# Routing the expert tokens through the overflow pass: overflow flag threshold and the rank tables of the two expert passes

A Trainium2 kernel in raw Bass, reviewed for correctness before it was run.

## The reference

~~~python
import jax, jax.numpy as jnp
from jax import lax
import numpy as np
D_MODEL = 1024
BATCH = 1
SEQ = 256
DEPTH = 2
ROPE_THETA = 10000.0
Q_BLOCK = 128
NORM_EPS = 1e-6
SUBLN_EPS = 1e-5
DA_HEAD_DIM = 64
DA_V_DIM = 2 * DA_HEAD_DIM
DA_WIDTH = D_MODEL // 2
DA_HEADS = DA_WIDTH // DA_V_DIM
MLA_V_DIM = 128
MLA_WIDTH = D_MODEL - DA_WIDTH
MLA_HEADS = MLA_WIDTH // MLA_V_DIM
MLA_Q_RANK = D_MODEL // 4
MLA_KV_RANK = D_MODEL // 8
MLA_NOPE_DIM = 64
MLA_ROPE_DIM = 32
MLA_QK_DIM = MLA_NOPE_DIM + MLA_ROPE_DIM
MIX_WIDTH = DA_WIDTH + MLA_WIDTH
IN_SIZES = (
    DA_HEADS * 2 * DA_HEAD_DIM,
    DA_HEADS * 2 * DA_HEAD_DIM,
    DA_HEADS * DA_V_DIM,
    MLA_Q_RANK,
    MLA_KV_RANK,
    MLA_ROPE_DIM,
)
IN_COLS = sum(IN_SIZES)
IN_SPLITS = [int(v) for v in np.cumsum(IN_SIZES)[:-1]]
FF_DENSE = 2816
N_EXPERTS = 8
TOP_K = 2
FF_EXPERT = (7 * D_MODEL) // 2
N_DENSE = (DEPTH + 1) // 2
N_MOE = DEPTH // 2
kernel_name = "hybrid_diffattn_mla_moe_encoder"
def rmsnorm(x, g, eps=NORM_EPS):
    xf = x.astype(jnp.float32)
    y = xf * lax.rsqrt(jnp.mean(xf * xf, axis=-1, keepdims=True) + eps)
    return (y * g.astype(jnp.float32)).astype(x.dtype)
def rope_tables(positions, dim):
    inv = 1.0 / (ROPE_THETA ** (jnp.arange(0, dim, 2, dtype=jnp.float32) / dim))
    ang = positions.astype(jnp.float32)[..., None] * inv
    return jnp.cos(ang), jnp.sin(ang)
def apply_rope(x, cos, sin):
    extra = x.ndim - 3
    shp = cos.shape[:2] + (1,) * extra + cos.shape[-1:]
    c, s = cos.reshape(shp), sin.reshape(shp)
    xf = x.astype(jnp.float32)
    half = x.shape[-1] // 2
    x1, x2 = xf[..., :half], xf[..., half:]
    return jnp.concatenate([x1 * c - x2 * s, x1 * s + x2 * c], axis=-1).astype(x.dtype)
def map_query_blocks(fn, q):
    b, s = q.shape[:2]
    nb = s // Q_BLOCK
    qb = jnp.moveaxis(q.reshape((b, nb, Q_BLOCK) + q.shape[2:]), 1, 0)
    out = lax.map(fn, qb)
    out = jnp.moveaxis(out, 0, 1)
    return out.reshape((b, s) + out.shape[3:])
def diff_attention(q, k, v, lam):
    scale = DA_HEAD_DIM ** -0.5
    kf = k.astype(jnp.float32)
    vf = v.astype(jnp.float32)
    def block(qb):
        s = jnp.einsum('bqhcd,bkhcd->bhcqk', qb.astype(jnp.float32), kf) * scale
        p = jax.nn.softmax(s, axis=-1)
        w = p[:, :, 0] - lam * p[:, :, 1]
        return jnp.einsum('bhqk,bkhd->bqhd', w, vf)
    return map_query_blocks(block, q)
def softmax_attention(q, k, v, scale):
    kf = k.astype(jnp.float32)
    vf = v.astype(jnp.float32)
    def block(qb):
        s = jnp.einsum('bqhd,bkhd->bhqk', qb.astype(jnp.float32), kf) * scale
        p = jax.nn.softmax(s, axis=-1)
        return jnp.einsum('bhqk,bkhd->bqhd', p, vf)
    return map_query_blocks(block, q)
def swiglu(h, w_gate, w_up, w_down):
    return (jax.nn.silu(h @ w_gate) * (h @ w_up)) @ w_down
def moe_swiglu(h, router, w_gate, w_up, w_down):
    b, s, d = h.shape
    t = h.reshape(b * s, d)
    logits = (t @ router).astype(jnp.float32)
    top_v, top_i = lax.top_k(logits, TOP_K)
    gates = jax.nn.softmax(top_v, axis=-1)
    combine = jnp.sum(jax.nn.one_hot(top_i, N_EXPERTS, dtype=jnp.float32)
                      * gates[..., None], axis=1)
    y = jnp.zeros((b * s, d), jnp.float32)
    for e in range(N_EXPERTS):
        ye = swiglu(t, w_gate[e], w_up[e], w_down[e]).astype(jnp.float32)
        y = y + combine[:, e:e + 1] * ye
    return y.reshape(b, s, d).astype(h.dtype)
def setup_inputs(seed: int = 0) -> dict:
    key = jax.random.key(seed)
    ks = jax.random.split(key, 24)
    f32 = jnp.float32
    def nrm(k, shape, fan_in):
        return jax.random.normal(k, shape, f32) * (fan_in ** -0.5)
    def gain(k, shape):
        return 1.0 + 0.01 * jax.random.normal(k, shape, f32)
    return {
        "x": jax.random.normal(ks[0], (BATCH, SEQ, D_MODEL), f32),
        "positions": jnp.tile(jnp.arange(SEQ, dtype=jnp.int32)[None, :], (BATCH, 1)),
        "w_in": nrm(ks[1], (DEPTH, D_MODEL, IN_COLS), D_MODEL),
        "w_out": nrm(ks[2], (DEPTH, MIX_WIDTH, D_MODEL), MIX_WIDTH),
        "norm_mix": gain(ks[3], (DEPTH, D_MODEL)),
        "norm_ffn": gain(ks[4], (DEPTH, D_MODEL)),
        "da_lambda_q1": 0.1 * jax.random.normal(ks[5], (DEPTH, DA_HEAD_DIM), f32),
        "da_lambda_k1": 0.1 * jax.random.normal(ks[6], (DEPTH, DA_HEAD_DIM), f32),
        "da_lambda_q2": 0.1 * jax.random.normal(ks[7], (DEPTH, DA_HEAD_DIM), f32),
        "da_lambda_k2": 0.1 * jax.random.normal(ks[8], (DEPTH, DA_HEAD_DIM), f32),
        "da_subln": gain(ks[9], (DEPTH, DA_V_DIM)),
        "mla_q_norm": gain(ks[10], (DEPTH, MLA_Q_RANK)),
        "mla_w_uq": nrm(ks[11], (DEPTH, MLA_Q_RANK, MLA_HEADS * MLA_QK_DIM), MLA_Q_RANK),
        "mla_kv_norm": gain(ks[12], (DEPTH, MLA_KV_RANK)),
        "mla_w_ukv": nrm(ks[13], (DEPTH, MLA_KV_RANK, MLA_HEADS * (MLA_NOPE_DIM + MLA_V_DIM)), MLA_KV_RANK),
        "ffn_w_gate": nrm(ks[14], (N_DENSE, D_MODEL, FF_DENSE), D_MODEL),
        "ffn_w_up": nrm(ks[15], (N_DENSE, D_MODEL, FF_DENSE), D_MODEL),
        "ffn_w_down": nrm(ks[16], (N_DENSE, FF_DENSE, D_MODEL), FF_DENSE),
        "moe_router": nrm(ks[17], (N_MOE, D_MODEL, N_EXPERTS), D_MODEL),
        "moe_w_gate": nrm(ks[18], (N_MOE, N_EXPERTS, D_MODEL, FF_EXPERT), D_MODEL),
        "moe_w_up": nrm(ks[19], (N_MOE, N_EXPERTS, D_MODEL, FF_EXPERT), D_MODEL),
        "moe_w_down": nrm(ks[20], (N_MOE, N_EXPERTS, FF_EXPERT, D_MODEL), FF_EXPERT),
        "norm_final": gain(ks[21], (D_MODEL,)),
    }
def reference(x, positions, w_in, w_out, norm_mix, norm_ffn,
              da_lambda_q1, da_lambda_k1, da_lambda_q2, da_lambda_k2, da_subln,
              mla_q_norm, mla_w_uq, mla_kv_norm, mla_w_ukv,
              ffn_w_gate, ffn_w_up, ffn_w_down,
              moe_router, moe_w_gate, moe_w_up, moe_w_down, norm_final):
    b, s, _ = x.shape
    cos_da, sin_da = rope_tables(positions, DA_HEAD_DIM)
    cos_ml, sin_ml = rope_tables(positions, MLA_ROPE_DIM)
    for l in range(DEPTH):
        h = rmsnorm(x, norm_mix[l])
        proj = h @ w_in[l]
        da_q, da_k, da_v, c_q, c_kv, k_rope = jnp.split(proj, IN_SPLITS, axis=-1)
        da_q = apply_rope(da_q.reshape(b, s, DA_HEADS, 2, DA_HEAD_DIM), cos_da, sin_da)
        da_k = apply_rope(da_k.reshape(b, s, DA_HEADS, 2, DA_HEAD_DIM), cos_da, sin_da)
        da_v = da_v.reshape(b, s, DA_HEADS, DA_V_DIM)
        lambda_init = 0.8 - 0.6 * float(np.exp(-0.3 * l))
        lam = (jnp.exp(jnp.sum(da_lambda_q1[l].astype(jnp.float32) * da_lambda_k1[l].astype(jnp.float32)))
               - jnp.exp(jnp.sum(da_lambda_q2[l].astype(jnp.float32) * da_lambda_k2[l].astype(jnp.float32)))
               + lambda_init)
        o_da = diff_attention(da_q, da_k, da_v, lam)
        o_da = rmsnorm(o_da, da_subln[l], SUBLN_EPS) * (1.0 - lambda_init)
        o_da = o_da.reshape(b, s, DA_WIDTH).astype(x.dtype)
        q = (rmsnorm(c_q, mla_q_norm[l]) @ mla_w_uq[l]).reshape(b, s, MLA_HEADS, MLA_QK_DIM)
        q = jnp.concatenate([q[..., :MLA_NOPE_DIM],
                             apply_rope(q[..., MLA_NOPE_DIM:], cos_ml, sin_ml)], axis=-1)
        kv = (rmsnorm(c_kv, mla_kv_norm[l]) @ mla_w_ukv[l]).reshape(
            b, s, MLA_HEADS, MLA_NOPE_DIM + MLA_V_DIM)
        k_nope, v_ml = kv[..., :MLA_NOPE_DIM], kv[..., MLA_NOPE_DIM:]
        k_pe = apply_rope(k_rope[:, :, None, :], cos_ml, sin_ml)
        k = jnp.concatenate([k_nope, jnp.broadcast_to(k_pe, (b, s, MLA_HEADS, MLA_ROPE_DIM))], axis=-1)
        o_ml = softmax_attention(q, k, v_ml, MLA_QK_DIM ** -0.5)
        o_ml = o_ml.reshape(b, s, MLA_WIDTH).astype(x.dtype)
        x = x + jnp.concatenate([o_da, o_ml], axis=-1) @ w_out[l]
        h = rmsnorm(x, norm_ffn[l])
        if l % 2 == 0:
            i = l // 2
            x = x + swiglu(h, ffn_w_gate[i], ffn_w_up[i], ffn_w_down[i])
        else:
            i = l // 2
            x = x + moe_swiglu(h, moe_router[i], moe_w_gate[i], moe_w_up[i], moe_w_down[i])
    return rmsnorm(x, norm_final)
_drawn_inputs = setup_inputs
def setup_inputs(seed=0):
    import zlib
    import numpy as np
    out = dict(_drawn_inputs(seed))
    spreads = {}
    factors = {'norm_ffn': 6.272,
     'da_subln': 4.694,
     'mla_q_norm': 8.0,
     'mla_kv_norm': 8.0,
     'norm_final': 5.486}
    for name, (base, spread) in spreads.items():
        noise = np.random.default_rng([zlib.crc32(name.encode()), seed]).standard_normal(out[name].shape)
        drawn = base * np.exp(spread * noise) if base else spread * noise
        out[name] = __import__('jax').numpy.asarray(drawn.astype(out[name].dtype))
    for name, factor in factors.items():
        out[name] = (out[name] * factor).astype(out[name].dtype)
    return out
~~~

## The kernel before

This version passed the check below.

Parts that the change does not touch are left out, as marked.

~~~python
from contextlib import ExitStack
import numpy as np
import concourse.bass as bass
from concourse import mybir
P = 128
D = 1024
S = 256
TOKS = S // P
KC = D // P
DEPTH = 2
NORM_EPS, SUBLN_EPS = 1e-6, 1e-5
DA_HEADS, DA_DIM, DA_V = 4, 64, 128
DA_COLS = DA_HEADS * 2 * DA_DIM
HALF = DA_DIM // 2
ML_HEADS, NOPE, ROPE, ML_V = 4, 64, 32, 128
ML_QK = NOPE + ROPE
Q_RANK, KV_RANK = 256, 128
ML_Q_COLS = ML_HEADS * ML_QK
KV_HEAD = NOPE + ML_V
KV_COLS = ML_HEADS * KV_HEAD
REST = Q_RANK + KV_RANK + ROPE
IN_COLS = 3 * DA_COLS + REST
FREQS = HALF + ROPE // 2
FF_DENSE, FF_EXPERT = 2816, 3584
EXPERTS = 8
FB = 512
DENSE_STEPS = -(-FF_DENSE // FB)
DENSE_LAST = FF_DENSE - (DENSE_STEPS - 1) * FB
STEPS = FF_EXPERT // FB
UNIT = 1024
TILE_UNITS = 4
SLOTS = 3
RING = 6
AHEAD = 5
LAYER_UNITS = (4 + 2) * TILE_UNITS
DENSE_UNITS = 2 * TILE_UNITS * DENSE_STEPS + TILE_UNITS * (DENSE_STEPS - 1) + DENSE_LAST // P
DENSE_TILES = 3 * DENSE_STEPS
STEP_UNITS, STEP_TILES = 3 * TILE_UNITS, 3
EXPERT_UNITS, EXPERT_TILES = STEPS * STEP_UNITS, STEPS * STEP_TILES
LAYER_TILES = 6
UNIT0 = (0, LAYER_UNITS + DENSE_UNITS)
TILE0 = (0, LAYER_TILES + DENSE_TILES)
MOE_UNIT, MOE_TILE = UNIT0[1] + LAYER_UNITS, TILE0[1] + LAYER_TILES
DENSE_UNIT, DENSE_TILE = LAYER_UNITS, LAYER_TILES
SHORT_TILE = DENSE_TILE + DENSE_TILES - 1
SHORT_BY = TILE_UNITS - DENSE_LAST // P
assert STEP_UNITS % RING == 0 and STEP_TILES % SLOTS == 0
JOBS = 12
DA_JOBS = DA_HEADS * TOKS
TWO_PI = 2 * np.pi
_C1 = float(np.float32(np.round(TWO_PI * 2**7) / 2**7))
_C2 = float(np.float32(np.round((TWO_PI - _C1) * 2**19) / 2**19))
_C3 = float(np.float32(TWO_PI - _C1 - _C2))
PI_DOWN = 3.1415925
NORM_PARTS, HEAD_PARTS = 4, 2
LAYER_PARTS = 2 * NORM_PARTS + HEAD_PARTS
IN_TILES = ((3 * DA_COLS, REST), (0, DA_COLS), (DA_COLS, DA_COLS), (2 * DA_COLS, DA_COLS))
def parts_before(norm):
    return norm // 2 * LAYER_PARTS + norm % 2 * (NORM_PARTS + HEAD_PARTS)
def lambda_init(layer):
    return 0.8 - 0.6 * float(np.exp(-0.3 * layer))
def rope_freqs():
    f = [1.0 / (np.float32(10000.0) ** (np.arange(0, d, 2, dtype=np.float32) / np.float32(d))) for d in (DA_DIM, ROPE)]
    return np.concatenate(f).astype(np.float32)[None, :]
class Place:
    def __init__(self, unit, tile, e=None, fb=None):
        self.unit, self.tile, self.e, self.fb = unit, tile, e, fb
    def plus(self, units, tiles):
        return Place(self.unit + units, self.tile + tiles, self.e, self.fb)
    def _dyn(self, n, per_expert, per_step):
        for reg, per in ((self.e, per_expert), (self.fb, per_step)):
            if reg is not None:
                n = reg * per + n
        return n
# ... lines 75 to 86 left out
def encoder(nc, x_in, positions, w_in, w_out, norm_mix, norm_ffn, lq1, lk1, lq2, lk2, da_subln, mla_q_norm, mla_w_uq,
# ... lines 88 to 90 left out
    ALU, ACT, AX = mybir.AluOpType, mybir.ActivationFunctionType, mybir.AxisListType
    with ExitStack() as ctx:
        def sb(name, shape, dt=F32):
            return ctx.enter_context(nc.sbuf_tensor(name, shape, dt))
        def sem(name):
            return ctx.enter_context(nc.semaphore(name))
# ... lines 97 to 112 left out
        ARENA = 13184
# ... lines 114 to 195 left out
        share = sb("share", [P, TOKS, EXPERTS + 1])
        rank = [sb(f"rank{i}", [P, TOKS, EXPERTS + 1]) for i in range(2)]
        most = sb("most", [P, 1])
        over = sb("over", [P, 1])
        over_i = sb("over_i", [P, 1], I32)
        pick = sb("pick", [P, TOKS, P], F32R)
        psum = ctx.enter_context(nc.psum_tensor("psum", [P, 8, 512], F32))
# ... lines 203 to 258 left out
        def _(sp):
# ... lines 260 to 316 left out
            attention(1)
            def experts(unit0, tile0):
                with sp.Fori(0, EXPERTS) as e:
                    first = Place(unit0, tile0, e=e)
# ... lines 321 to 327 left out
                    load(Place(unit0 + 8 + STEP_UNITS * (STEPS - 1), tile0 + 2 + STEP_TILES * (STEPS - 1), e=e), 0,
                         mdown_v[e, STEPS - 1], FB // P * D)
            experts(MOE_UNIT, MOE_TILE)
            load_gain(4)
            sp.wait_ge(flag_ready, 1)
            some_over = sp.value_load(over_i[0:1, 0:1], min_val=0, max_val=1)
            with sp.If(some_over == 1):
                experts(MOE_UNIT + EXPERTS * EXPERT_UNITS, MOE_TILE + EXPERTS * EXPERT_TILES)
            for t in range(TOKS):
                sp.wait_ge(h_ready, parts_before(4) + 2 * (t + 1))
# ... lines 338 to 340 left out
        def _(pool):
# ... lines 342 to 347 left out
            pool.affine_select(out=ident[:, :], in_=ident[:, :], compare_op=ALU.not_equal, fill=1.0, base=0,
                               pattern=[[-1, P]], channel_multiplier=1).then_inc(consts, 1)
            pool.affine_select(out=before[:, :], in_=before[:, :], compare_op=ALU.is_gt, fill=0.0, base=0,
                               pattern=[[1, P]], channel_multiplier=-1).then_inc(consts, 1)
            pool.iota(slot_no[:, :], pattern=[[1, P]], base=0, channel_multiplier=0,
                      allow_small_or_imprecise_dtypes=True).then_inc(consts, 1)
            pool.iota(expert_no[:, :, :], pattern=[[0, TOKS], [1, EXPERTS]], base=-EXPERTS, channel_multiplier=0,
                      allow_small_or_imprecise_dtypes=True).then_inc(consts, 1)
            for tab in (mask, share, rank[0], rank[1]):
                pool.memset(tab[:, :, EXPERTS:EXPERTS + 1], 0.0).then_inc(consts, 1)
        CONSTS = 11
        @block.scalar
        def _(sc):
# ... lines 361 to 522 left out
            sc.activation(rs["e"][:, :], rs["d"][:, :], ACT.Exp).then_inc(router_exp, 1)
            def experts(unit0, tile0, fb0, tok0, e0):
                def gather_hi(e):
                    for g in range(2):
# ... lines 527 to 539 left out
                def steps(e, reg):
                    step = Place(unit0 + 8, tile0 + 2, e=reg)
                    if reg is None:
                        step = step.plus(e * EXPERT_UNITS, e * EXPERT_TILES)
                    high(step, range(0, 9))
# ... lines 545 to 564 left out
                with sc.Fori(0, EXPERTS - 1) as e:
# ... lines 566 to 571 left out
                    step0(e + 1, nxt, range(1, 8))
                tail = steps(EXPERTS - 1, None)
                high(tail, [3])
                y_out(tail.plus(4, 1))
            experts(MOE_UNIT, MOE_TILE, DENSE_STEPS, DENSE_STEPS * TOKS, 0)
            sc.wait_ge(flag_ready, 1)
            some_over = sc.value_load(over_i[0:1, 0:1], min_val=0, max_val=1)
            with sc.If(some_over == 1):
                experts(MOE_UNIT + EXPERTS * EXPERT_UNITS, MOE_TILE + EXPERTS * EXPERT_TILES,
                        DENSE_STEPS + EXPERTS * STEPS, DENSE_STEPS * TOKS + EXPERTS * STEPS, EXPERTS)
            norm(4)
        @block.vector
        def _(ve):
# ... lines 585 to 614 left out
            def turn(k, first_bank):
                for g in range(4):
                    ve.wait_ge(tT_hi, 4 * k + g + 1)
                    t, c = g % 2, 4 * (g // 2)
                    at = (slice(None), slice(c, c + 4), slice(t * P, (t + 1) * P))
                    ve.tensor_tensor(hT_lo[at], bank[first_bank + g].rearrange("p (c t) -> p c t", c=4),
                                     hT_hi[at].bitcast(F32), ALU.subtract).then_inc(tT_lo, 1)
# ... lines 622 to 641 left out
            def attention(l):
# ... lines 643 to 649 left out
                ve.wait_ge(small_loaded, 80 * (l + 1))
                ve.tensor_scalar(sub_scaled[:, :], sub_gain[:, :], 1.0 - lambda_init(l), None, ALU.mult)
                ve.wait_ge(lat_sd_ready, l + 1)
                chain(ve.reciprocal(lat_r[:, :, :], lat_sd[:, :, :]))
# ... lines 654 to 691 left out
                for i in range(JOBS + 4):
# ... lines 693 to 723 left out
                    if 0 <= j < JOBS:
                        ve.wait_ge(pv_ready, base + j + 1)
                        if j < DA_JOBS:
                            t, hd = j % 2, j // 2
                            ins = ve.tensor_scalar(h[:, t, hd * P:(hd + 1) * P], bank[6 + j % 2][:, 0:P],
                                                   row_inv[:, j, 0:1], None, ALU.mult)
                        else:
                            t, pair = j % 2, (j - DA_JOBS) // 2
                            for c in range(2):
                                col = DA_HEADS * DA_V + (2 * pair + c) * P
                                ins = ve.tensor_scalar(h[:, t, col:col + P], bank[6 + j % 2][:, c * P:(c + 1) * P],
                                                       row_inv[:, j, c:c + 1], None, ALU.mult)
                        ins.then_inc(o_ready, 1)
                turn(3 * l + 1, 0)
                low(place, range(16 + AHEAD, 24))
                nxt = Place(place.unit + 24, place.tile + 6)
                low(nxt, [0])
                for n in range(2):
                    ve.wait_ge(unit_used, place.used(19 + 4 * n))
                    for t in range(TOKS):
                        xs = x[:, t, n * 512:(n + 1) * 512]
                        ins = ve.tensor_tensor(xs, xs, bank[4 + 2 * n + t], ALU.add)
                    ins.then_inc(x_added, 1)
                    if n == 0:
                        low(nxt, range(1, AHEAD))
                norm(2 * l + 1)
                turn(3 * l + 2, 0)
            def multiply(up_used, fb_count, toks, up_banks, cols):
                ve.wait_ge(silu_ready, fb_count)
                ve.wait_ge(unit_used, up_used)
                for t in range(toks):
                    ins = ve.tensor_tensor(act[:, t, 0:cols], silu[:, t, 0:cols], bank[up_banks[t]][:, 0:cols], ALU.mult)
                ins.then_inc(act_ready, 1)
            def act_lo(count, toks, banks, chunks):
                for t in range(toks):
                    ve.wait_ge(aT_hi_ready, count + t + 1)
                    at = (slice(None), slice(0, chunks), slice(t * P, (t + 1) * P))
                    ve.tensor_tensor(aT_lo[at], bank[banks[t]][:, 0:chunks * P].rearrange("p (c t) -> p c t", c=chunks),
                                     aT_hi[at].bitcast(F32), ALU.subtract).then_inc(aT_lo_ready, 1)
            def tables():
                ve.wait_ge(sines_ready, 1)
                for t in range(TOKS):
                    for a, f, n in ((0, 0, HALF), (DA_DIM, HALF, ROPE // 2)):
                        s, s_half = sines[:, 0, t, f:f + n], sines[:, 1, t, f:f + n]
                        ve.tensor_scalar(sin_t[:, t, a:a + n], s, -1.0, None, ALU.mult)
                        ve.tensor_copy(sin_t[:, t, a + n:a + 2 * n], s)
                        for i in range(2):
                            ins = ve.tensor_tensor(cos_t[:, t, a + i * n:a + (i + 1) * n], s_half, s_half, ALU.mult)
                chain(ins)
                chain(ve.tensor_scalar(cos_t[:, :, :], cos_t[:, :, :], -2.0, 1.0, ALU.mult, ALU.add))
                ve.wait_ge(lam_exp, 1)
                chain(ve.tensor_tensor(neg_lam[:, :], lam_exps[:, 1, :], lam_exps[:, 0, :], ALU.subtract))
                for l in range(DEPTH):
                    ins = ve.tensor_scalar(neg_lam[:, l:l + 1], neg_lam[:, l:l + 1], -lambda_init(l), None, ALU.add)
                chain(ins)
            norm(0)
            turn(0, 4)
            low(Place(0, 0), range(4), REST)
            low(Place(0, 0), [4])
            ve.wait_ge(rope_in, 32)
            chain(ve.tensor_copy(pos_f[:, :], pos_i[:, :]))
            for t in range(TOKS):
                ins = ve.tensor_scalar(angle[:, t, :], freq[:, :], pos_f[:, t:t + 1], None, ALU.mult)
            chain(ins)
            chain(ve.tensor_scalar(turns_i[:, :, :], angle[:, :, :], 1 / TWO_PI, None, ALU.mult))
            chain(ve.tensor_copy(turns_f[:, :, :], turns_i[:, :, :]))
            for c in (_C1, _C2, _C3):
                chain(ve.scalar_tensor_tensor(out=angle[:, :, :], in0=turns_f[:, :, :], scalar=-c, in1=angle[:, :, :],
                                              op0=ALU.mult, op1=ALU.add))
            ve.tensor_scalar(angle[:, :, :], angle[:, :, :], PI_DOWN, -PI_DOWN, ALU.min, ALU.max).then_inc(angles, 1)
            ve.wait_ge(lam_in, 64)
            for i in range(2):
                ins = ve.tensor_tensor(lam_prod[:, i, :, :], lam_vecs[:, 2 * i, :, :], lam_vecs[:, 2 * i + 1, :, :], ALU.mult)
            chain(ins)
            ve.tensor_reduce(lam_dots[:, :, :], lam_prod[:, :, :, :], AX.X, ALU.add).then_inc(dots, 1)
            ve.wait_ge(r_split, 1)
            ve.tensor_tensor(r_halves[:, :, 1, :], r_w[:, :, :], r_halves[:, :, 0, :].bitcast(F32), ALU.subtract).then_inc(r_split, 1)
            attention(0)
            low(Place(DENSE_UNIT, DENSE_TILE), range(AHEAD, 8))
            multiply(Place(DENSE_UNIT, DENSE_TILE).used(7), 1, TOKS, (2, 3), FB)
            with ve.Fori(0, DENSE_STEPS - 2) as i:
                step = Place(DENSE_UNIT + 8, DENSE_TILE + 2, fb=i)
                low(step, range(0, AHEAD))
                act_lo(i * TOKS, TOKS, (2, 3), FB // P)
                low(step, range(AHEAD, 12))
                multiply(step.used(7), i + 2, TOKS, (2, 3), FB)
            last = Place(DENSE_UNIT + 8 + STEP_UNITS * (DENSE_STEPS - 2), DENSE_TILE + 2 + STEP_TILES * (DENSE_STEPS - 2))
            low(last, range(0, AHEAD), DENSE_LAST)
            act_lo((DENSE_STEPS - 2) * TOKS, TOKS, (2, 3), FB // P)
            low(last, range(AHEAD, 8), DENSE_LAST)
            low(last, range(8, 12))
            multiply(last.used(7), DENSE_STEPS, TOKS, (2, 3), DENSE_LAST)
            low(last, range(12, 12 + DENSE_LAST // P))
            act_lo((DENSE_STEPS - 1) * TOKS, TOKS, (2, 3), DENSE_LAST // P)
            low(Place(UNIT0[1], TILE0[1]), range(4), REST)
            low(Place(UNIT0[1], TILE0[1]), [4])
            ve.wait_ge(unit_used, Place(UNIT0[1], TILE0[1]).used(-1))
            for t in range(TOKS):
                for half in range(2):
                    xs = x[:, t, half * 512:(half + 1) * 512]
                    ins = ve.tensor_tensor(xs, xs, bank[4 + 2 * t + half][:, :], ALU.add)
            ins.then_inc(x_added, 1)
            norm(2)
            turn(3, 4)
            attention(1)
            ve.wait_ge(routed_ps, 1)
            shape = [P, TOKS, EXPERTS]
            def wide(a):
                return a[:, :].unsqueeze(2).to_broadcast(shape)
            chain(ve.tensor_copy(logit_halves[:, :, :, :],
                                 bank[5][:, 0:TOKS * 2 * EXPERTS].rearrange("p (t i e) -> p t i e", t=TOKS, i=2)))
            chain(ve.tensor_tensor(rt["logits"][:, :, :], logit_halves[:, :, 0, :], logit_halves[:, :, 1, :], ALU.add))
            ve.wait_ge(consts, CONSTS)
            def best(logits, m, eq, cand, i, onehot):
                chain(ve.tensor_reduce(rs[m][:, :], rt[logits][:, :, :], AX.X, ALU.max))
                chain(ve.tensor_tensor(rt[eq][:, :, :], rt[logits][:, :, :], wide(rs[m]), ALU.is_equal))
                chain(ve.tensor_tensor(rt[cand][:, :, :], rt[eq][:, :, :], expert_no[:, :, :], ALU.mult))
                chain(ve.tensor_reduce(rs[i][:, :], rt[cand][:, :, :], AX.X, ALU.min))
                chain(ve.tensor_tensor(rt[onehot][:, :, :], expert_no[:, :, :], wide(rs[i]), ALU.is_equal))
            best("logits", "m1", "eq", "cand", "i1", "first")
            chain(ve.scalar_tensor_tensor(out=rt["logits2"][:, :, :], in0=rt["first"][:, :, :], scalar=-3e38,
                                          in1=rt["logits"][:, :, :], op0=ALU.mult, op1=ALU.add))
            best("logits2", "m2", "eq2", "cand2", "i2", "second")
            ve.tensor_tensor(rs["d"][:, :], rs["m2"][:, :], rs["m1"][:, :], ALU.subtract).then_inc(router_d, 1)
            ve.tensor_tensor(mask[:, :, 0:EXPERTS], rt["first"][:, :, :], rt["second"][:, :, :], ALU.add).then_inc(mask_ready, 1)
            for t in range(TOKS):
                ve.wait_ge(h_hi_ready, t + 1)
                ve.tensor_tensor(h_lo[:, t, :], h[:, t, :], h_hi[:, t, :].bitcast(F32), ALU.subtract).then_inc(h_split, 1)
            ve.wait_ge(ranked_ps, 1)
            ranks = bank[6][:, 0:TOKS * EXPERTS].rearrange("p (t e) -> p t e", t=TOKS)
            chain(ve.tensor_copy(rank[0][:, :, 0:EXPERTS], ranks))
            def gates():
                ve.wait_ge(router_exp, 1)
                chain(ve.tensor_scalar(rs["e1"][:, :], rs["e"][:, :], 1.0, None, ALU.add))
                chain(ve.reciprocal(rs["g1"][:, :], rs["e1"][:, :]))
                chain(ve.tensor_tensor(rs["g2"][:, :], rs["g1"][:, :], rs["e"][:, :], ALU.mult))
                ve.tensor_tensor(rt["w1"][:, :, :], rt["first"][:, :, :], wide(rs["g1"]), ALU.mult)
                chain(ve.tensor_tensor(rt["w2"][:, :, :], rt["second"][:, :, :], wide(rs["g2"]), ALU.mult))
                chain(ve.tensor_tensor(share[:, :, 0:EXPERTS], rt["w1"][:, :, :], rt["w2"][:, :, :], ALU.add))
                ve.tensor_scalar(rank[1][:, :, 0:EXPERTS], ranks, -float(P), None, ALU.add)
                chain(ve.tensor_reduce(most[:, :], bank[6][:, TOKS * EXPERTS:(TOKS + 1) * EXPERTS], AX.X, ALU.max))
                chain(ve.tensor_scalar(over[:, :], most[:, :], float(P), None, ALU.is_gt))
                ve.tensor_copy(over_i[:, :], over[:, :]).then_inc(flag_ready, 1)
            def experts(unit0, tile0, fb0, tok0, e0, ranks):
                def col(table, t, e):
                    return table[:, t, bass.ds(e, 1)] if not isinstance(e, int) else table[:, t, e:e + 1]
                def choose(e):
                    for t in range(TOKS):
                        ins = ve.tensor_scalar(pick[:, t, :], slot_no[:, :], col(ranks, t, e), col(mask, t, e),
                                               ALU.is_equal, ALU.mult)
                    ins.then_inc(pick_ready, 1)
                def gather_lo(e):
                    for g in range(2):
                        ve.wait_ge(gathered, (e + e0) * 4 + g + 3)
                        ve.tensor_copy(g_lo[:, 4 * g:4 * g + 4, :],
                                       bank[3 + g][:, :].rearrange("p (c t) -> p c t", c=4)).then_inc(g_lo_ready, 1)
                def add_out(e):
                    for g in range(4):
                        ve.wait_ge(scattered, (e + e0) * 4 + g + 1)
                        t, half = g % 2, g // 2
                        xs = x[:, t, half * 512:(half + 1) * 512]
                        ve.tensor_tensor(xs, xs, bank[(7, 2, 1, 7)[g]][:, :], ALU.add).then_inc(scatter_added, 1)
                def step0(e, place, add):
                    gather_lo(e)
                    for t in range(TOKS):
                        ins = ve.tensor_scalar(give[:, t, :], slot_no[:, :], col(ranks, t, e), col(share, t, e),
                                               ALU.is_equal, ALU.mult)
                    ins.then_inc(give_ready, 1)
                    choose(e + 1)
                    if add:
                        low(place, range(1, 4))
                        add_out(e - 1)
                        low(place, range(4, 8))
                    else:
                        low(place, range(AHEAD, 8))
                def steps(e, reg):
                    step = Place(unit0 + 8, tile0 + 2, e=reg)
                    if reg is None:
                        step = step.plus(e * EXPERT_UNITS, e * EXPERT_TILES)
                    low(step, range(0, AHEAD))
                    multiply(step.used(-1), e * STEPS + (fb0 + 1), 1, (1,), FB)
                    low(step, range(AHEAD, 9))
                    act_lo(e * STEPS + tok0, 1, (2,), FB // P)
                    low(step, range(9, 12))
                    multiply(step.used(7), e * STEPS + (fb0 + 2), 1, (1,), FB)
                    with ve.Fori(0, STEPS - 2) as i:
                        step = Place(step.unit + STEP_UNITS, step.tile + STEP_TILES, e=reg, fb=i)
                        low(step, range(0, AHEAD))
                        act_lo(e * STEPS + i + (tok0 + 1), 1, (2,), FB // P)
                        low(step, range(AHEAD, 12))
                        multiply(step.used(7), e * STEPS + i + (fb0 + 3), 1, (1,), FB)
                    tail = Place(step.unit + STEP_UNITS * (STEPS - 2), step.tile + STEP_TILES * (STEPS - 2), e=reg)
                    low(tail, range(2))
                    act_lo(e * STEPS + (tok0 + STEPS - 1), 1, (2,), FB // P)
                    low(tail, range(2, 4))
                    return tail.plus(4, 1)
                first = Place(unit0, tile0)
                choose(0)
                if e0:
                    low(first, range(AHEAD))
                else:
                    gates()
                step0(0, first, False)
                with ve.Fori(0, EXPERTS - 1) as e:
                    nxt = steps(e, e)
                    low(nxt, [0])
                    step0(e + 1, nxt, True)
                steps(EXPERTS - 1, None)
                add_out(EXPERTS - 1)
                ve.wait_ge(scatter_added, (e0 + EXPERTS) * 4)
            experts(MOE_UNIT, MOE_TILE, DENSE_STEPS, DENSE_STEPS * TOKS, 0, rank[0])
            ve.wait_ge(flag_ready, 1)
            some_over = ve.value_load(over_i[0:1, 0:1], min_val=0, max_val=1)
            with ve.If(some_over == 1):
                experts(MOE_UNIT + EXPERTS * EXPERT_UNITS, MOE_TILE + EXPERTS * EXPERT_TILES,
                        DENSE_STEPS + EXPERTS * STEPS, DENSE_STEPS * TOKS + EXPERTS * STEPS, EXPERTS, rank[1])
            ve.sem_inc(x_added, 1)
            norm(4)
        @block.tensor
        def _(pe):
            def product(out_ap, a_hi, a_lo, b_hi, b_lo, first, last):
                pe.matmul(out_ap, a_hi, b_hi, start=first, stop=False)
                pe.matmul(out_ap, a_hi, b_lo, start=False, stop=False)
                return pe.matmul(out_ap, a_lo, b_hi, start=False, stop=last)
            def columns(place, i0, a_hi, a_lo, toks, banks, cols, turned_now=None):
                for u in range(TILE_UNITS):
                    if turned_now is not None and u % 2 == 0:
                        pe.wait_ge(tT_lo, 4 * turned_now + u + 2)
                    pe.wait_ge(lo_ready, place.used(i0 + u))
                    r = place.ring(i0 + u)
                    for c in range(2):
                        k = 2 * u + c
                        for t in range(toks):
                            tk = slice(t * P, (t + 1) * P)
                            w = slice(c * 512, c * 512 + cols)
                            ins = product(bank[banks[t]][:, 0:cols], a_hi[:, k, tk], a_lo[:, k, tk],
                                          w_hi[r][:, w], w_lo[r][:, w], k == 0, k == KC - 1)
                    ins.then_inc(unit_used, 1)
            def down(place, i0, toks, banks, chunks, first, last):
                for c in range(chunks):
                    pe.wait_ge(lo_ready, place.used(i0 + c))
                    r = place.ring(i0 + c)
                    for t in range(toks):
                        tk = slice(t * P, (t + 1) * P)
                        for half in range(2):
                            w = slice(half * 512, (half + 1) * 512)
                            ins = product(bank[banks[2 * t + half]][:, :], aT_hi[:, c, tk], aT_lo[:, c, tk],
                                          w_hi[r][:, w], w_lo[r][:, w], first and c == 0, last and c == chunks - 1)
                    ins.then_inc(unit_used, 1)
            def turn(k, first_bank, waits):
                for g in range(4):
                    pe.wait_ge(*waits[g])
                    t, c0 = g % 2, 4 * (g // 2)
                    for c in range(4):
                        ins = pe.transpose(bank[first_bank + g][:, c * P:(c + 1) * P], h[:, t, (c0 + c) * P:(c0 + c + 1) * P],
                                           ident[:, :])
                    ins.then_inc(turned, 1)
            def turn_norm(k, norm, first_bank):
                turn(k, first_bank, [(h_ready, parts_before(norm) + g + 1) for g in range(4)])
            def attention(l):
                place = Place(UNIT0[l], TILE0[l])
                turn_norm(3 * l, 2 * l, 4)
                columns(place, 0, hT_hi, hT_lo, TOKS, (0, 1), REST, 3 * l)
                columns(place, 4, hT_hi, hT_lo, TOKS, (2, 3), FB)
                pe.wait_ge(lat_ready, l + 1)
                pe.wait_ge(v_copied, 2 * l + 1)
                for c in range(2):
                    for t in range(TOKS):
                        ins = pe.transpose(bank[0][:, c * S + t * P:c * S + (t + 1) * P], latent[:, t, c * P:(c + 1) * P], ident[:, :])
                ins.then_inc(lat_turned, 1)
                for t in range(TOKS):
                    ins = pe.transpose(bank[1][:, t * P:(t + 1) * P], latent[:, t, Q_RANK:], ident[:, :])
                ins.then_inc(lat_turned, 1)
                columns(place, 8, hT_hi, hT_lo, TOKS, (4, 5), FB)
                pe.wait_ge(small_loaded, 80 * (l + 1))
                pe.wait_ge(cqT_ready, l + 1)
                pe.wait_ge(ckT_ready, l + 1)
                for t in range(TOKS):
                    for c in range(2):
                        ins = pe.matmul(bank[t][:, 0:ML_Q_COLS], cqT[:, c, t * P:(t + 1) * P], w_uq[:, c, :],
                                        start=(c == 0), stop=(c == 1))
                ins.then_inc(ml_proj, 1)
                columns(place, 12, hT_hi, hT_lo, TOKS, (6, 7), FB)
                for t in range(TOKS):
                    pe.wait_ge(rotated, 2 * l + t + 1)
                    for i in range(2):
                        ins = pe.matmul(bank[2 + 2 * t + i][:, 0:2 * KV_HEAD], ckT[:, t * P:(t + 1) * P],
                                        w_ukv[:, 2 * i * KV_HEAD:2 * (i + 1) * KV_HEAD], start=True, stop=True)
                    ins.then_inc(ml_proj, 1)
                pe.wait_ge(ml_qk, 2 * l + 1)
                for g in range(4):
                    src = (q_rot, k_rot)[g // 2]
                    if g == 2:
                        pe.wait_ge(v_copied, 2 * l + 2)
                    for hh in range(2):
                        hd = 2 * (g % 2) + hh
                        for t in range(TOKS):
                            ins = pe.transpose(bank[(0, 1, 6, 7)[g]][:, hh * S + t * P:hh * S + (t + 1) * P],
                                               src[:, t, hd * P:(hd + 1) * P], ident[:, :])
                    ins.then_inc(da_turned, 1)
                pe.wait_ge(ml_qk, 2 * l + 2)
                for kind, src in enumerate((q_ml, k_ml)):
                    for g in range(2):
                        for hh in range(2):
                            for t in range(TOKS):
                                ins = pe.transpose(bank[2 + 2 * kind + g][0:ML_QK, hh * S + t * P:hh * S + (t + 1) * P],
                                                   src[:, t, 2 * g + hh, :], ident[:, :])
                        ins.then_inc(ml_turned, 1)
                base = JOBS * l
                pe.wait_ge(da_qT, 2 * l + 2)
                pe.wait_ge(da_kT, 2 * l + 2)
                for i in range(JOBS + 3):
                    j = i
                    if j < JOBS:
                        if j >= 2:
                            pe.wait_ge(probs_ready, base + j - 1)
                        if j == 1:
                            pe.wait_ge(ml_qT, 2 * l + 2)
                            pe.wait_ge(ml_kT, 2 * l + 2)
                        t = j % 2
                        for c in range(2):
                            if j < DA_JOBS:
                                part = slice(c * DA_DIM, (c + 1) * DA_DIM)
                                q, k = qT_da[part, j // 2, t * P:(t + 1) * P], kT_da[part, j // 2, :]
                            else:
                                hd = 2 * ((j - DA_JOBS) // 2) + c
                                q, k = qT_ml[0:ML_QK, hd, t * P:(t + 1) * P], kT_ml[0:ML_QK, hd, :]
                            ins = pe.matmul(scores[j % 2][:, c, :], q, k, start=True, stop=True)
                        ins.then_inc(scored, 1)
                    j = i - 2
                    if 0 <= j < JOBS:
                        pe.wait_ge(mix_ready, base + j + 1)
                        if j >= 2:
                            pe.wait_ge(probsT_ready, base + j - 1)
                        for c in range(1 if j < DA_JOBS else 2):
                            for kc in range(TOKS):
                                src = mixed[j % 2][:, kc * P:(kc + 1) * P] if j < DA_JOBS else probs[j % 2][:, c, kc * P:(kc + 1) * P]
                                ins = pe.transpose(bank[4 + j % 2][:, c * S + kc * P:c * S + (kc + 1) * P], src, ident[:, :])
                        ins.then_inc(probs_turned, 1)
                    j = i - 3
                    if 0 <= j < JOBS:
# ... lines 1065 to 1079 left out
                for n in range(2):
                    columns(place, 16 + 4 * n, hT_hi, hT_lo, TOKS, (4 + 2 * n, 5 + 2 * n), FB, None if n else 3 * l + 1)
                turn_norm(3 * l + 2, 2 * l + 1, 0)
            def turn_act(count, toks, banks, chunks):
# ... lines 1084 to 1091 left out
            Y = (4, 5, 6, 7)
            def dense_step(place, count, cols, first, turned_now=None):
                if not (isinstance(count, int) and count == 1):
                    pe.wait_ge(silu_ready, count - 1)
# ... lines 1096 to 1098 left out
                columns(place, 4, hT_hi, hT_lo, TOKS, (2, 3), cols)
                if first is not None:
                    down(place, 8, TOKS, Y, FB // P, first, False)
                turn_act(count, TOKS, (2, 3), cols // P)
            dense_step(Place(DENSE_UNIT, DENSE_TILE), 1, FB, None, 2)
            dense_step(Place(DENSE_UNIT + 8, DENSE_TILE + 2), 2, FB, True)
            with pe.Fori(0, DENSE_STEPS - 3) as i:
# ... lines 1106 to 1124 left out
            E = EXPERTS
# ... lines 1126 to 1130 left out
            pe.matmul(bank[6][:, 2 * E:3 * E], ones[:, :], m[1], start=False, stop=True).then_inc(ranked_ps, 1)
            def experts(unit0, tile0, fb0, tok0, e0):
                def gather(e, lo):
                    src = h_lo if lo else h_hi
# ... lines 1135 to 1155 left out
                def steps(e, reg):
                    step = Place(unit0 + 8, tile0 + 2, e=reg)
                    if reg is None:
                        step = step.plus(e * EXPERT_UNITS, e * EXPERT_TILES)
                    pe.wait_ge(silu_ready, e * STEPS + (fb0 + 1))
# ... lines 1161 to 1191 left out
                with pe.Fori(0, EXPERTS - 1) as e:
# ... lines 1193 to 1198 left out
                    step0(e + 1, tail.plus(4, 1), True)
                tail = steps(EXPERTS - 1, None)
                finish(EXPERTS - 1, tail)
                scatter(EXPERTS - 1)
            experts(MOE_UNIT, MOE_TILE, DENSE_STEPS, DENSE_STEPS * TOKS, 0)
            pe.wait_ge(flag_ready, 1)
            some_over = pe.value_load(over_i[0:1, 0:1], min_val=0, max_val=1)
            with pe.If(some_over == 1):
                experts(MOE_UNIT + EXPERTS * EXPERT_UNITS, MOE_TILE + EXPERTS * EXPERT_TILES,
                        DENSE_STEPS + EXPERTS * STEPS, DENSE_STEPS * TOKS + EXPERTS * STEPS, EXPERTS)
_INS = ["x", "positions", "w_in", "w_out", "norm_mix", "norm_ffn", "da_lambda_q1", "da_lambda_k1", "da_lambda_q2",
        "da_lambda_k2", "da_subln", "mla_q_norm", "mla_w_uq", "mla_kv_norm", "mla_w_ukv", "ffn_w_gate", "ffn_w_up",
        "ffn_w_down", "moe_router", "moe_w_gate", "moe_w_up", "moe_w_down", "norm_final"]
def kernel(**inputs):
# ... lines 1213 to 1216 left out
    for name in _INS + ["rope_freqs"]:
        a = rope_freqs() if name == "rope_freqs" else np.ascontiguousarray(inputs[name])
        arrays[f"in_{name}"] = a
        args.append(nc.dram_tensor(f"in_{name}", a.shape, mybir.dt.from_np(a.dtype), kind="ExternalInput").ap())
    out = nc.dram_tensor("out_x", (1, S, D), mybir.dt.float32, kind="ExternalOutput").ap()
# ... lines 1222 to 1225 left out
~~~

## The change

The mixture layer runs each expert on a block of 128 token slots and has a second pass for experts that draw more than 128 tokens. This version makes the overflow flag true whenever any expert has a token, so the second pass always runs. It also exchanges the two rank tables: the first pass serves ranks 128 and up, and the second serves ranks 0 to 127. The sum over both passes should still equal the reference, with the second pass now doing the real work.

~~~diff
--- before.py
+++ after.py
@@ -861,9 +861,9 @@
                 chain(ve.tensor_tensor(rt["w2"][:, :, :], rt["second"][:, :, :], wide(rs["g2"]), ALU.mult))
                 chain(ve.tensor_tensor(share[:, :, 0:EXPERTS], rt["w1"][:, :, :], rt["w2"][:, :, :], ALU.add))
                 ve.tensor_scalar(rank[1][:, :, 0:EXPERTS], ranks, -float(P), None, ALU.add)
                 chain(ve.tensor_reduce(most[:, :], bank[6][:, TOKS * EXPERTS:(TOKS + 1) * EXPERTS], AX.X, ALU.max))
-                chain(ve.tensor_scalar(over[:, :], most[:, :], float(P), None, ALU.is_gt))
+                chain(ve.tensor_scalar(over[:, :], most[:, :], 0.0, None, ALU.is_gt))
                 ve.tensor_copy(over_i[:, :], over[:, :]).then_inc(flag_ready, 1)
             def experts(unit0, tile0, fb0, tok0, e0, ranks):
                 def col(table, t, e):
                     return table[:, t, bass.ds(e, 1)] if not isinstance(e, int) else table[:, t, e:e + 1]
@@ -930,14 +930,14 @@
                     step0(e + 1, nxt, True)
                 steps(EXPERTS - 1, None)
                 add_out(EXPERTS - 1)
                 ve.wait_ge(scatter_added, (e0 + EXPERTS) * 4)
-            experts(MOE_UNIT, MOE_TILE, DENSE_STEPS, DENSE_STEPS * TOKS, 0, rank[0])
+            experts(MOE_UNIT, MOE_TILE, DENSE_STEPS, DENSE_STEPS * TOKS, 0, rank[1])
             ve.wait_ge(flag_ready, 1)
             some_over = ve.value_load(over_i[0:1, 0:1], min_val=0, max_val=1)
             with ve.If(some_over == 1):
                 experts(MOE_UNIT + EXPERTS * EXPERT_UNITS, MOE_TILE + EXPERTS * EXPERT_TILES,
-                        DENSE_STEPS + EXPERTS * STEPS, DENSE_STEPS * TOKS + EXPERTS * STEPS, EXPERTS, rank[1])
+                        DENSE_STEPS + EXPERTS * STEPS, DENSE_STEPS * TOKS + EXPERTS * STEPS, EXPERTS, rank[0])
             ve.sem_inc(x_added, 1)
             norm(4)
         @block.tensor
         def _(pe):
~~~

## The check

The check is the build for the chip, then a run in the instruction-level simulator with its race detector on. The run must end, and the outputs must be finite and agree with the reference within bounds. The ways it can end:

A. it passes
B. a data race: two accesses to the same memory (SBUF, PSUM or DRAM) that nothing orders, a PSUM bank conflict among them
C. a semaphore race: a wait that different increments can meet, or an increment or clear that is not ordered with a wait and can change what the wait sees
D. deadlock or hang: instructions wait on each other for ever, whether the build finds the cycle, the simulator stops, or the run times out
E. NaN or inf turns up in an output or on the way
F. wrong values: finite, but they differ from the reference by more than the check allows
G. a read of memory that was never written or still holds another tile's data, or an access out of bounds
H. the build refuses the kernel: no space, an operand or instruction that the hardware rules do not allow, or a check of the builder such as low-precision accumulation
I. the chip stops the program with an error

## The review, before the run

**Rank tables, the riskiest place.** Pool writes only the spare column of each table: `pool.memset(tab[:, :, EXPERTS:EXPERTS + 1], 0.0)`. Columns 0 to 7 of `rank[0]` are filled by `chain(ve.tensor_copy(rank[0][:, :, 0:EXPERTS], ranks))` before any expert code runs. Columns 0 to 7 of `rank[1]` are filled in one place only, inside `gates()`: `ve.tensor_scalar(rank[1][:, :, 0:EXPERTS], ranks, -float(P), None, ALU.add)`.

The Vector `experts` body runs `choose(0)` first, and then `gates()` when `e0` is 0. With the old argument `rank[0]` this was sound. Now `choose(0)` of the first pass passes `col(rank[1], t, 0)` as a per-partition scalar before `gates()` has issued. `rank[1]` has its own `sb(...)` allocation, so no earlier data sits there. For both values of t, 128 partitions read a never-written word, which is NaN in the simulator.

**What the NaN would do.** `is_equal` against NaN gives 0, and 0 times a finite `mask` is 0, so `pick` stays finite. With a mean load of 64 tokens per expert (256 × 2 / 8), ranks of 128 and more are unlikely, so the correct `pick` is probably zero as well. Values alone might therefore survive. The failure rests on the read itself being rejected.

**Later reads of `rank[1]`.** `give` in `step0(0)` and `choose(1)` onward come after `gates()`. The unchained write precedes two chained Vector instructions, the same idiom as `w1` before `w2`. Safe. The write in `gates()` against the early read in `choose(0)` is separated by several chained instructions. Safe.

**Flag.** `most` is the largest expert count, so `most > 0.0` is always 1. `over_i` stays within `max_val=1`. All four visible readers wait for `flag_ready` ≥ 1 before `value_load`, so every engine takes the same branch.

**Second-pass counts.**
- Units advance by 8 × 7 × 12 = 672, divisible by `RING` = 6. Tiles advance by 168, divisible by `SLOTS` = 3.
- `silu_ready` starts at 6 + 56 + 1 and `aT_hi_ready` at 12 + 56 + 1, which continues the 56 steps of the first pass.
- `gathered`, `scattered` and `scatter_added` advance 4 per expert. The second pass starts at 32, as `(e + e0) * 4` assumes.
- `give_ready` advances 8 per pass.
- `pick_ready` advances 9 per pass, because `step0(7)` calls `choose(8)`. If the omitted PE gather waits for `e + e0 + 1`, the second pass's first wait is met by the spare increment and PE could read `pick` during the new write. This code never ran in the passing version, and the wait is not shown.

**Weight prefetch.** In the second pass Vector runs `low(first, range(AHEAD))`. In the first pass attention's `low(nxt, ...)` calls do that job. The matching loads and high halves on the other queues are partly omitted.

**PSUM.** `gates()` uses the outer `ranks`, a view of `bank[6]`, not the parameter of the same name. Its position relative to the bank's users is unchanged.

**Residual.** `add_out` updates `x` on Vector only. Each pass ends with `ve.wait_ge(scatter_added, (e0 + EXPERTS) * 4)`, so the second pass and `norm(4)` see finished sums. Safe.

**Numerics.** A first pass with no selected tokens carries zeros through SiLU and the product and adds zeros. The second pass uses the full `mask` and `share` with `rank[0]`, so the total is unchanged.

**Shapes and build.** No operand shape, dtype or allocation changes, so the builder sees the same kinds of instruction as before.

**Least trusted:** `choose(0)` ahead of `gates()`, now that the first pass is given `rank[1]`.

Chances: A 24%, B 10%, C 3%, D 5%, E 14%, F 3%, G 40%, H 1%, I 0%.

Forecast: G.

## The result

The version read memory that it had not written, or went out of bounds.

~~~text
RuntimeError: Attempt to read data for sbuf tensor rank1 (id: 92) accessed memory that's uninitialized
~~~

## The repair

A later version passed the same check. Against the failing version:

~~~diff
--- before.py
+++ after.py
@@ -912,23 +912,23 @@
                         act_lo(e * STEPS + i + (tok0 + 1), 1, (2,), FB // P)
                         low(step, range(AHEAD, 12))
                         multiply(step.used(7), e * STEPS + i + (fb0 + 3), 1, (1,), FB)
                     tail = Place(step.unit + STEP_UNITS * (STEPS - 2), step.tile + STEP_TILES * (STEPS - 2), e=reg)
                     low(tail, range(2))
                     act_lo(e * STEPS + (tok0 + STEPS - 1), 1, (2,), FB // P)
                     low(tail, range(2, 4))
                     return tail.plus(4, 1)
                 first = Place(unit0, tile0)
+                if e0 == 0:
+                    gates()
                 choose(0)
                 if e0:
                     low(first, range(AHEAD))
-                else:
-                    gates()
                 step0(0, first, False)
                 with ve.Fori(0, EXPERTS - 1) as e:
                     nxt = steps(e, e)
                     low(nxt, [0])
                     step0(e + 1, nxt, True)
                 steps(EXPERTS - 1, None)
                 add_out(EXPERTS - 1)
                 ve.wait_ge(scatter_added, (e0 + EXPERTS) * 4)
             experts(MOE_UNIT, MOE_TILE, DENSE_STEPS, DENSE_STEPS * TOKS, 0, rank[1])
~~~

## Which parts matter

Each of these was run through the same check:

- only the part of the repair at lines 921 to 921 (from `choose(0)`) of the failing version: passed the check
- only the part of the repair at lines 924 to 925 (from `else:`) of the failing version: read memory that it had not written, or went out of bounds, as before

## Why

**Fault.** The change gives the first Vector pass the other rank table: `experts(MOE_UNIT, MOE_TILE, DENSE_STEPS, DENSE_STEPS * TOKS, 0, rank[1])`. The body of `experts` was written for a table that is complete on entry. `rank[0]` is complete there, because `chain(ve.tensor_copy(rank[0][:, :, 0:EXPERTS], ranks))` stands earlier in the Vector stream. `rank[1]` is not.

Two visible lines write `rank[1]`. Pool's `pool.memset(tab[:, :, EXPERTS:EXPERTS + 1], 0.0)` writes column 8 only. Columns 0 to 7 are written by `ve.tensor_scalar(rank[1][:, :, 0:EXPERTS], ranks, -float(P), None, ALU.add)`, which stands inside `gates()`.

**Order of events in the first pass, with `e0` equal to 0:**
1. `choose(0)` issues. Its `e` is the integer 0, so `col(ranks, t, e)` is `rank[1][:, t, 0:1]`, used as a per-partition scalar of the `tensor_scalar` into `pick`.
2. Only then does the `else:` branch call `gates()`, which writes that column.

The first of the two trips over `t` already reads column 0 before any write. The tool names exactly this tensor: "sbuf tensor rank1 ... accessed memory that's uninitialized". This is a fault of program order on one engine, so no wait or semaphore count is involved.

**Repair.** The lines that cure it are `if e0 == 0:` and `gates()` placed ahead of `choose(0)`. Applied alone, they passed. In that run the old `else:` call remained, so the first pass ran `gates()` twice and raised `flag_ready` to 2. The waits on `flag_ready` ask for at least 1, and rewriting the tables with the same values did no harm in the check.

Deleting `else:` and its `gates()` alone failed as before, which fits: no visible line then fills columns 0 to 7 of `rank[1]`. That deletion has no share in the cure. It only removes the duplicate call once the earlier one exists.

This is a cure and not a silencing. Column 0 holds the true rank minus 128 when `choose(0)` reads it, rather than a filler written to satisfy the checker.

**What has nothing to do with the message.** The threshold `0.0` in the flag and the use of `rank[0]` in the second pass both stay in the version that passed. With `0.0` the flag is 1 whenever any expert has a token, so that passing run also went through the second pass.

**Not settled.** The message names the tensor but neither the instruction nor the trip. That the reader is `choose(0)` follows from the visible code and from the run of the first part. Whether the failing version would have produced right numbers without the refusal is not run.

## On a chip

Probably little harm on these inputs, by the code alone and not run: stale bytes could select wrong tokens, or none, in `pick` for expert 0, but `give` is built after `gates()` from the true table and is zero for expert 0 unless that expert draws more than 128 tokens. With more than 128 tokens, the tokens of rank 128 and up could be gathered wrongly or lost, giving wrong values with no error. The stale value enters `pick` only through `is_equal`, so a NaN or infinity would spread only if that compare let it through; nothing shown settles that, or what those bytes would hold.

## The review in hindsight

The review was right, in cause and in letter. The deciding step was to ask which line fills columns 0 to 7 of each table and where it stands: "Now `choose(0)` of the first pass passes `col(rank[1], t, 0)` as a per-partition scalar before `gates()` has issued." It also separated the spare column, which Pool clears, from columns 0 to 7, one of which `choose(0)` reads.

One real flaw is the weight it left on passing. Having traced a read that precedes every visible write to those columns, it still gave A 24%, and the nearest it came to a reason is "Values alone might therefore survive". Surviving values do not help where the read itself is refused.

Its suspicion about the spare `pick_ready` increment was properly marked as depending on lines not shown. The repaired version ran the second pass and passed, so that suspicion did not become a failure in this check.

## What to carry to other kernels

When a call is given a different table, list every line that writes the table, with the columns each covers, and compare their places in the instruction stream with the callee's first read. A helper called midway through the callee can be the only producer, and the old argument may have been ready earlier for reasons that the new one does not share. Partial initialisation, such as clearing a spare column, does not cover the other columns that are read. Move the producer ahead of the first reader, and check that the producer's own inputs are ready there and that the reader is ordered after its write; in the runs above adding the earlier call alone was enough to pass, and deleting the later call alone was not.
